# A change to a kernel

A Trainium2 kernel in raw Bass. Each change is traced through the code before it is run; then its result is given, and at the end why.

## The inputs

From the reference program:

~~~python
D_MODEL = 1024
BATCH = 1
SEQ = 256
DEPTH = 1
D_MIX = D_MODEL
ATTN_WIDTH = D_MIX // 2
HGRN_WIDTH = D_MIX - ATTN_WIDTH
ATTN_HEAD_DIM = 64
N_Q_HEADS = ATTN_WIDTH // ATTN_HEAD_DIM
N_KV_HEADS = 2
KV_WIDTH = N_KV_HEADS * ATTN_HEAD_DIM
WINDOW = 128
ATTN_BLOCK = 128
HGRN_HEAD_DIM = 128
N_HGRN_HEADS = HGRN_WIDTH // HGRN_HEAD_DIM
HGRN_CHUNK = 64
N_EXPERTS = 32
TOP_K = 4
D_EXPERT = D_MODEL
SWIGLU_LIMIT = 7.0
SWIGLU_ALPHA = 1.702
LN_EPS = 1e-5
RMS_EPS = 1e-6
DEEPNORM_ALPHA = (2.0 * DEPTH) ** 0.25
DEEPNORM_BETA = (8.0 * DEPTH) ** -0.25
IN_WIDTHS = (ATTN_WIDTH, KV_WIDTH, KV_WIDTH, HGRN_WIDTH, HGRN_WIDTH, HGRN_WIDTH, HGRN_WIDTH, HGRN_WIDTH)
IN_COLS = sum(IN_WIDTHS)
IN_SPLITS = tuple(int(c) for c in np.cumsum(IN_WIDTHS)[:-1])
kernel_name = 'hymba_swa_hgrn2_moe_encoder'
_drawn_inputs = setup_inputs
def setup_inputs(seed: int = 0) -> dict:
    key = jax.random.key(seed)
    ks = jax.random.split(key, 20)
    f32 = jnp.float32
    nrm = lambda k, shape, sc: jax.random.normal(k, shape, f32) * sc
    col_scale = jnp.concatenate([
        jnp.full((w,), sc, f32) for w, sc in zip(
            IN_WIDTHS, (1.0, 1.0, DEEPNORM_BETA, 1.0, DEEPNORM_BETA, 1.0, 1.0, 1.0))])
    return {
        'x': nrm(ks[0], (BATCH, SEQ, D_MODEL), 1.0),
        'emb_ln_g': 1.0 + nrm(ks[1], (D_MODEL,), 0.02),
        'emb_ln_b': nrm(ks[2], (D_MODEL,), 0.02),
        'w_in': nrm(ks[3], (DEPTH, D_MODEL, IN_COLS), D_MODEL ** -0.5) * col_scale,
        'attn_sink': nrm(ks[4], (DEPTH, N_Q_HEADS), 0.5),
        'hgrn_lb_logits': nrm(ks[5], (2, DEPTH + 1, HGRN_WIDTH), 0.1),
        'hgrn_norm_g': 1.0 + nrm(ks[6], (DEPTH, HGRN_WIDTH), 0.02),
        'w_out': nrm(ks[7], (DEPTH, D_MIX, D_MODEL), D_MIX ** -0.5 * DEEPNORM_BETA),
        'ln1_g': 1.0 + nrm(ks[8], (DEPTH, D_MODEL), 0.02),
        'ln1_b': nrm(ks[9], (DEPTH, D_MODEL), 0.02),
        'w_router': nrm(ks[10], (DEPTH, D_MODEL, N_EXPERTS), D_MODEL ** -0.5),
        'b_router': nrm(ks[11], (DEPTH, N_EXPERTS), 0.01),
        'w_up': nrm(ks[12], (DEPTH, N_EXPERTS, D_MODEL, 2 * D_EXPERT), D_MODEL ** -0.5),
        'b_up': nrm(ks[13], (DEPTH, N_EXPERTS, 2 * D_EXPERT), 0.01),
        'w_down': nrm(ks[14], (DEPTH, N_EXPERTS, D_EXPERT, D_MODEL), D_EXPERT ** -0.5 * DEEPNORM_BETA),
        'b_down': nrm(ks[15], (DEPTH, N_EXPERTS, D_MODEL), 0.01),
        'ln2_g': 1.0 + nrm(ks[16], (DEPTH, D_MODEL), 0.02),
        'ln2_b': nrm(ks[17], (DEPTH, D_MODEL), 0.02),
    }
def setup_inputs(seed=0):
    import zlib
    import numpy as np
    out = dict(_drawn_inputs(seed))
    spreads = {}
    factors = {'attn_sink': 4.59,
     'hgrn_norm_g': 4.64,
     'b_router': 2.935,
     'b_up': 8.0,
     'b_down': 8.0,
     'ln2_g': 2.864,
     'ln2_b': 2.874}
    for name, (base, spread) in spreads.items():
        noise = np.random.default_rng([zlib.crc32(name.encode()), seed]).standard_normal(out[name].shape)
        drawn = base * np.exp(spread * noise) if base else spread * noise
        out[name] = __import__('jax').numpy.asarray(drawn.astype(out[name].dtype))
    for name, factor in factors.items():
        out[name] = (out[name] * factor).astype(out[name].dtype)
    return out
~~~

## The kernel

This version passes the check below. Parts that the changes do not touch are left out, as marked.

~~~python
from contextlib import ExitStack
import concourse.bass as bass
from concourse import mybir
F32 = mybir.dt.float32
I32 = mybir.dt.int32
U32 = mybir.dt.uint32
ALU = mybir.AluOpType
ACT = mybir.ActivationFunctionType
AX_X = mybir.AxisListType.X
P = 128
TOPK = 4
WINDOW = 128
HG_CHUNK = 64
# ... lines 14 to 19 left out
def counted(eng, sem):
    state = {"n": 0}
    def tick(ins):
        state["n"] += 1
        ins.then_inc(sem, 1)
    def settle():
        eng.wait_ge(sem, state["n"])
    def link(ins):
        tick(ins)
        settle()
    return link, tick, settle, state
def encoder_layer(nc, x, emb_ln_g, emb_ln_b, w_in, attn_sink, hgrn_lb_logits, hgrn_norm_g, w_out,
                  ln1_g, ln1_b, w_router, b_router, w_up, b_up, w_down, b_down, ln2_g, ln2_b, out):
    D = x.shape[2]
    KT = D // P
    TT = x.shape[1] // P
    TOK = TT * P
    NE = w_router.shape[2]
    FF = w_down.shape[2]
    HQ = attn_sink.shape[1]
    DH, NG = 64, 2
    QPG = HQ // NG
    HW = hgrn_norm_g.shape[1]
    NH = HW // P
# ... lines 44 to 53 left out
    WBUF = 3
    with ExitStack() as ctx:
# ... lines 56 to 59 left out
        bank = [ctx.enter_context(nc.psum_tensor(f"bank{i}", [P, 512], F32)) for i in range(8)]
        ring = sb("ring", [P, CHUNKS, CW])
        wbuf = sb("wbuf", [P, WBUF, 4096])
# ... lines 63 to 65 left out
        hg = [dict(k=wide(8 + d * 8), C=wide(9 + d * 8), A=wide(10 + d * 8), Dl=wide(11 + d * 8),
                   qrel=wide(12 + d * 8), krel=wide(13 + d * 8), kp=wide(14 + d * 8), qe=wide(15 + d * 8))
              for d in range(2)]
        score = [wide(0), wide(1)]
# ... lines 70 to 82 left out
        hT = sb("hT", [P, KT, TOK])
# ... lines 84 to 96 left out
        ih = mixa[:, 1024:2048].rearrange("p (t n) -> p t n", t=TT)
# ... lines 98 to 100 left out
        SIDE = CHUNKS - len(side)
        va = sb("va", [P, TT, P])
        ident = sb("ident", [P, P])
# ... lines 104 to 112 left out
        normg = sb("normg", [P, HW])
        wr = sb("wr", [P, KT, NE])
        br = sb("br", [P, NE])
        sink = sb("sink", [P, HQ])
        rows = sb("rows", [32, P])
        embT = sb("embT", [P, 2, KT])
        lbt = sb("lbt", [P, 2, 2, NH])
# ... lines 120 to 143 left out
        base = sb("base", [NE, NPASS])
        plan = sb("plan", [1, NPASS + 2], I32)
# ... lines 146 to 155 stand in the diff
                 "actT_ready y_ready glu_ready sig_ready act_ready acc_ready stored dve_step act_step pool_step tail_step").split()
        s = {n: sem(n) for n in names}
        win_in = [sem(f"win_in{i}") for i in range(WBUF)]
# ... lines 159 to 162 left out
        BATCH = [(t, g) for t in range(TT) for g in range(NG)]
        def two(kind, b):
# ... lines 165 to 177 stand in the diff
        def job_is_done(eng, j):
            eng.wait_ge(s["job_done"], J[j] + 1)
        def job_is_read(eng, j):
            eng.wait_ge(job_read[J[j] % 4], J[j] // 4 + 1)
        def job_bank(j):
            return bank[J[j] % 4]
        def read(ins, j):
# ... lines 185 to 190 stand in the diff
        w_out_v = w_out[0].rearrange("(k p) n -> p k n", p=P)
        up_v = w_up[0].rearrange("e (k p) n -> e k p n", p=P)
# ... lines 193 to 196 left out
        def load_chunk(sp, e, c, aside=False):
            dst = side[c - SIDE] if aside else ring[:, c, :]
            if c < UPC:
                src = up_v[e, c] if isinstance(e, int) else up_v[bass.ds(e, 1), c].rearrange("a p n -> (a p) n")
            else:
                dst = dst.rearrange("p (a n) -> p a n", a=2)
                src = dn_v[e, c - UPC] if isinstance(e, int) else \
                    dn_v[bass.ds(e, 1), c - UPC].rearrange("o p a n -> (o p) a n")
            sp.dma_start(dst, src).then_inc(side_in[c - SIDE] if aside else chunk_in[c], 16)
        @block.sync
        def _(sp):
            for t in range(TT):
                sp.dma_start(X[:, t, :], x_v[:, t, :]).then_inc(s[f"x_in{t}"], 16)
            for g, (_, c0, w) in enumerate(GROUPS):
                if g >= WBUF:
                    sp.wait_ge(s["proj_done"], g - WBUF + 1)
# ... lines 213 to 220 stand in the diff
                             w_out_v[:, 4 * i:4 * i + 4, :]).then_inc(s["wout_in"], 16)
            sp.wait_ge(s["attn_cat"], len(BATCH))
            sp.dma_start(lnp[:, 0, :], ln1_g[0].partition_broadcast(P)).then_inc(s["ln1_in"], 16)
            sp.dma_start(lnp[:, 1, :], ln1_b[0].partition_broadcast(P)).then_inc(s["ln1_in"], 16)
            EARLY = (0, 1, 4, 6, 8, 10)
            for c in EARLY:
                load_chunk(sp, 0 if c < SIDE else 1, c)
            sp.wait_ge(s["rec_cat"], TT)
            for c in range(SIDE):
                if c not in EARLY:
                    load_chunk(sp, 0, c)
            sp.wait_ge(s["mix_half"], TT)
            sp.wait_ge(s["job_done"], J["catT", 3, 0] + 1)
            for c in range(SIDE, CHUNKS):
                load_chunk(sp, 0, c, aside=True)
            sp.wait_ge(s["zeroed"], 3)
            sp.dma_start(bup[0:NE, :], b_up[0]).then_inc(s["bias_in"], 16)
            sp.dma_start(ysb[0:NE, :], b_down[0]).then_inc(s["bias_in"], 16)
# ... lines 239 to 241 left out
            sp.wait_ge(s["x1_ready"], 2 * TT)
            sp.dma_start(lnp[:, 0, :], ln2_g[0].partition_broadcast(P)).then_inc(s["ln2_in"], 16)
            sp.dma_start(lnp[:, 1, :], ln2_b[0].partition_broadcast(P)).then_inc(s["ln2_in"], 16)
            def replaces(p, c):
                sp.wait_ge(s["chunk_used"], p * CHUNKS + c + 1)
# ... lines 247 to 261 left out
            sp.wait_ge(s["plan_ready"], 3)
# ... lines 263 to 268 left out
            for t in range(TT):
                sp.wait_ge(s["acc_ready"], t + 1)
                sp.dma_start(out_v[:, t, :], acc[:, t, :]).then_inc(s["stored"], 16)
            sp.wait_ge(s["stored"], 16 * TT)
        @block.gpsimd
        def _(pool):
            link, _, _, _ = counted(pool, s["pool_step"])
            const, _, _, _ = counted(pool, s["consts"])
# ... lines 277 to 306 left out
            job_is_done(pool, ("hT", 1, 1))
            pool.wait_ge(s["emb_in"], 32)
            for t in range(TT):
                link(g.tensor_tensor(X[:, t, :], X[:, t, :], lnp[:, 0, :], ALU.mult))
                link(g.tensor_tensor(X[:, t, :], X[:, t, :], lnp[:, 1, :], ALU.add))
# ... lines 312 to 317 stand in the diff
        CONSTS, EPS_CONSTS, IDENT_CONSTS = 12, 2, 3
        @block.scalar
        def _(act):
            a = nc.scalar
            link, tick, settle, _ = counted(act, s["act_step"])
# ... lines 323 to 332 stand in the diff
            def preload(f):
                link(a.activation(warm[:, :], epsc[:, 0:1], f))
            def turned(kind, t, i):
                job_is_done(act, (kind, t, i))
                read(a.copy(hT[:, 4 * i:4 * i + 4, t * P:(t + 1) * P],
                            job_bank((kind, t, i))[:, :].rearrange("p (k n) -> p k n", k=4)), (kind, t, i))
            act.wait_ge(s["consts"], EPS_CONSTS)
# ... lines 340 to 346 stand in the diff
                for k in range(4):
                    ins = a.activation(hT[:, k, t * P:(t + 1) * P], job_bank(("hT", t, 0))[:, k * P:(k + 1) * P],
                                       ACT.Identity, bias=embT[:, 1, k:k + 1], scale=embT[:, 0, k:k + 1])
                    if k < 3:
# ... lines 351 to 356 stand in the diff
                name = f"zf{d}"
                act.wait_ge(s["proj_done"], GI[name] + 1)
                tick(a.activation(hg[d]["k"][:, 0:512], proj_bank(name, 0)[:, :], ACT.Sigmoid))
                a.activation(hg[d]["k"][:, 512:1024], proj_bank(name, 1)[:, :], ACT.Sigmoid).then_inc(proj_read[GI[name]], 1)
            def log_gate(d):
                act.wait_ge(s["logf_ready"], d + 1)
                a.activation(hg[d]["C"], hg[d]["qe"], ACT.Ln).then_inc(s["logf_in"], 1)
            def exps(d):
                act.wait_ge(s["exps_in"], 2 * d + 1)
                a.activation(hg[d]["qrel"], hg[d]["A"], ACT.Exp).then_inc(s["k_ready"], 1)
                a.activation(hg[d]["krel"], hg[d]["A"], ACT.Exp, scale=-1.0).then_inc(s["k_ready"], 1)
                act.wait_ge(s["exps_in"], 2 * d + 2)
                a.activation(hg[d]["kp"], hg[d]["Dl"], ACT.Exp).then_inc(s["k_ready"], 1)
                a.activation(hg[d]["qe"], hg[d]["C"], ACT.Exp).then_inc(s["k_ready"], 1)
            def probs(b):
                act.wait_ge(s["mx_ready"], b + 1)
                for j in range(QPG):
                    sc = score[b % 2][:, j * TOK:(j + 1) * TOK]
                    tick(a.activation(sc, sc, ACT.Exp, bias=nm[:, b % 2, j:j + 1], scale=DH ** -0.5,
                                      accum_out=den[:, b % 2, j:j + 1]))
                settle()
                a.activation(es[:, b % 2, :], es[:, b % 2, :], ACT.Exp).then_inc(s["prob_ready"], 1)
            def probs_turned(b):
                if b >= 2:
                    job_is_done(act, ("pv", b - 2, 0))
                for h in range(2):
# ... lines 383 to 392 stand in the diff
            act.wait_ge(s["proj_done"], GI["qa"] + 1)
            tick(a.copy(qaT[:, 0:2, :].rearrange("p k n -> p (k n)"), proj_bank("qa", 0)[:, :]))
            a.copy(qaT[:, 2:4, :].rearrange("p k n -> p (k n)"), proj_bank("qa", 1)[:, :]).then_inc(proj_read[GI["qa"]], 1)
# ... lines 396 to 407 left out
            act.wait_ge(s["proj_done"], GI["ih"] + 1)
            tick(a.copy(ih[:, 0, :], proj_bank("ih", 0)[:, :]))
            a.copy(ih[:, 1, :], proj_bank("ih", 1)[:, :]).then_inc(proj_read[GI["ih"]], 1)
# ... lines 411 to 416 left out
            def cat_turned(i):
                job_is_done(act, ("catT", i, 0))
                read(a.copy(hT[:, 2 * i:2 * i + 2, :].rearrange("p k n -> p (k n)"), job_bank(("catT", i, 0))[:, :]),
                     ("catT", i, 0))
            cat_turned(0)
            cat_turned(1)
            preload(ACT.Sqrt)
            for t in range(TT):
                job_is_done(act, ("o", t, 0))
                for h in range(NH):
                    w = slice(h * P, (h + 1) * P)
                    ins = a.activation(scanm[:, t * HW + h * P:t * HW + (h + 1) * P], job_bank(("o", t, 0))[:, w], ACT.Square,
                                       accum_out=ssq[:, t, h:h + 1])
# ... lines 430 to 438 stand in the diff
            ln_std(1, 1)
            turned("x1T", 1, 0)
            preload(ACT.Exp)
            act.wait_ge(s["top_ready"], 1)
            for t in range(TT):
                a.activation(g4[:, t, :], m8[:, t, 0:TOPK], ACT.Exp, bias=nm0[:, t:t + 1],
                             accum_out=gs[:, t:t + 1]).then_inc(s["g4_ready"], 1)
            def tokens_in(p):
                act.wait_ge(s["gath_done"], p + 1)
                a.copy(xg, bank[0][:, :]).then_inc(s["xg_ready"], 1)
                act.wait_ge(s["xT_ps"], p + 1)
                a.copy(xT.rearrange("p (c i) s -> p i c s", c=2),
                       bank[1][:, :].rearrange("p (i c s) -> p i c s", i=4, c=2)).then_inc(s["xT_ready"], 1)
            def expert_pass(p, last=False):
# ... lines 453 to 459 left out
                a.copy(putT[:, :], bank[2][:, 0:TOK]).then_inc(s["put_ready"], 1)
                act.wait_ge(s["actT_ps"], p + 1)
                a.copy(actT, bank[3][:, :]).then_inc(s["actT_ready"], 1)
                tokens_in(p + 1)
                act.wait_ge(s["chunk_used"], (p + 1) * CHUNKS)
                for n in range(2):
                    a.copy(ysb[:, n * 512:(n + 1) * 512], bank[2 + n][:, :]).then_inc(s["y_ready"], 1)
# ... lines 467 to 469 left out
            act.wait_ge(s["bias_in"], 32)
# ... lines 471 to 480 left out
        def _(dve):
            v = nc.vector
            link, tick, settle, vstate = counted(dve, s["dve_step"])
            def norm_stats(src, t):
                for h in range(2):
                    tick(v.bn_stats(st[:, t, h, :], src[:, t, h * 512:(h + 1) * 512]))
                settle()
                v.bn_aggr(mv[:, t, :], st[:, t, :, :]).then_inc(s["var_ready"], 1)
            def turned(kind, t, i):
                job_is_done(dve, (kind, t, i))
                read(v.tensor_copy(hT[:, 4 * i:4 * i + 4, t * P:(t + 1) * P],
                                   job_bank((kind, t, i))[:, :].rearrange("p (k n) -> p k n", k=4)), (kind, t, i))
            for t in range(TT):
                dve.wait_ge(s[f"x_in{t}"], 16)
                norm_stats(X, t)
                dve.wait_ge(s["std_ready"], t + 1)
# ... lines 497 to 506 stand in the diff
                for k in range(4):
                    ins = v.tensor_scalar(hT[:, 4 + k, t * P:(t + 1) * P], job_bank(("hT", t, 1))[:, k * P:(k + 1) * P],
                                          embT[:, 0, 4 + k:5 + k], embT[:, 1, 4 + k:5 + k], ALU.mult, ALU.add)
                    if k < 3:
                        tick(ins)
                settle()
                read(ins, ("hT", t, 1))
            link(v.tensor_tensor(lbs[:, :, :], lbt[:, :, 0, :], lbt[:, :, 1, :], ALU.max))
            v.tensor_tensor(lbe[:, :, :, :], lbt[:, :, :, :],
                            lbs[:, :, :].unsqueeze(2).broadcast_to([P, 2, 2, NH]), ALU.subtract).then_inc(s["lbm_ready"], 1)
            dve.wait_ge(s["consts"], CONSTS)
# ... lines 518 to 524 left out
            dve.wait_ge(s["proj_done"], GI["kv"] + 1)
            dve.wait_ge(s["zeroed"], 1)
# ... lines 527 to 529 left out
                    tick(v.tensor_copy(kpad[r, g, o, :], proj_bank("kv", 0)[r, g * TOK:(g + 1) * TOK]))
            tick(v.tensor_copy(va[:, :, :], proj_bank("kv", 1)[:, 0:TOK].rearrange("p (t n) -> p t n", t=TT)))
            settle()
            dve.sem_inc(proj_read[GI["kv"]], 1)
# ... lines 534 to 553 left out
                v.tensor_tensor(cseq(B["Dl"]), C3[:, :, last:last + 1].broadcast_to(shape), C3,
                                ALU.subtract).then_inc(s["exps_in"], 1)
            def q_in():
                dve.wait_ge(s["proj_done"], GI["qh"] + 1)
                tick(v.tensor_copy(qhT[:, 0:512], proj_bank("qh", 0)[:, :]))
                tick(v.tensor_copy(qhT[:, 512:1024], proj_bank("qh", 1)[:, :]))
                settle()
                dve.sem_inc(proj_read[GI["qh"]], 1)
            def scaled(d):
# ... lines 563 to 566 left out
                v.tensor_tensor(B["kp"], B["kp"], B["k"], ALU.mult).then_inc(s["kpT_ready"], 1)
# ... lines 568 to 572 left out
            def scores(b):
# ... lines 574 to 576 left out
                for h in range(2):
                    job_is_done(dve, ("score", b, h))
                    for q in range(2):
                        head = g * QPG + 2 * h + q
                        slope = 2.0 ** (-8.0 * (head + 1) / HQ)
                        ins = v.scalar_tensor_tensor(
# ... lines 583 to 596 left out
            def mixed(b):
                t, g = BATCH[b]
                dve.wait_ge(s["prob_ready"], b + 1)
# ... lines 600 to 607 left out
                dve.sem_inc(s["attn_cat"], 1)
                dve.sem_inc(job_read[J["pv", b, 0] % 4], 1)
# ... lines 610 to 615 left out
            def states(d, i):
# ... lines 617 to 620 left out
                else:
                    job_is_read(dve, ("kv", d, i - 1))
                    for h in range(NH):
                        w = slice(h * P, (h + 1) * P)
                        ins = v.scalar_tensor_tensor(out=S(d, i)[:, w], in0=S(d, i - 1)[:, w],
# ... lines 626 to 630 left out
            dve.wait_ge(s["par_in"], 64)
# ... lines 632 to 648 left out
            for t in range(TT):
                dve.wait_ge(s["zg_sig"], t + 1)
                link(v.tensor_tensor(gz[:, t, :], gz[:, t, :], proj_bank("zg", t)[:, :], ALU.mult))
                link(v.tensor_tensor(gz[:, t, :], gz[:, t, :], normg[:, :], ALU.mult))
            dve.sem_inc(proj_read[GI["zg"]], 1)
# ... lines 654 to 656 left out
            for t in range(TT):
                dve.wait_ge(s["rms_std"], t + 1)
                link(v.reciprocal(rr[:, t, :], rr[:, t, :]))
                for h in range(NH):
                    tick(v.scalar_tensor_tensor(
                        out=cat[:, t, HQ * DH + h * P:HQ * DH + (h + 1) * P],
                        in0=job_bank(("o", t, 0))[:, h * P:(h + 1) * P],
                        scalar=rr[:, t, h:h + 1], in1=gz[:, t, h * P:(h + 1) * P], op0=ALU.mult, op1=ALU.mult))
# ... lines 665 to 673 stand in the diff
                link(v.tensor_tensor(lg[:, t, :], bank[4 + t][:, 0:NE], br[:, :], ALU.add))
                link(v.max(m8[:, t, :], lg[:, t, :]))
                tick(v.max_index(i8[:, t, :], m8[:, t, :], lg[:, t, :]))
            for t in range(TT):
                for n in range(2):
                    dve.wait_ge(s["mix_done"], 2 * t + n + 1)
                    w = slice(n * 512, n * 512 + 512)
                    tick(v.scalar_tensor_tensor(out=X[:, t, w], in0=X[:, t, w], scalar=DEEP_ALPHA,
                                                in1=bank[4 + 2 * t + n][:, :], op0=ALU.mult, op1=ALU.add))
                settle()
                norm_stats(X, t)
                dve.wait_ge(s["var_ready"], TT + t + 1)
                dve.wait_ge(s["ln1_in"], 32)
                for n in range(2):
# ... lines 688 to 694 left out
                    v.scalar_tensor_tensor(out=X[:, t, w], in0=X[:, t, w], scalar=rstd[:, t:t + 1],
                                           in1=lnp[:, 1, w], op0=ALU.mult, op1=ALU.add).then_inc(s["x1_ready"], 1)
# ... lines 697 to 718 left out
            v.tensor_copy(bsel[:, :], ident[:, 0:1].broadcast_to([P, SLOTS])).then_inc(s["picked"], 1)
# ... lines 720 to 799 left out
            _, t3, s3, tail = counted(dve, s["tail_step"])
            dve.wait_ge(s["ln2_in"], 32)
# ... lines 802 to 807 left out
            for t in range(TT):
                dve.wait_ge(s["var_ready"], 2 * TT + t + 1)
                for n in range(2):
                    w = slice(n * 512, n * 512 + 512)
# ... lines 812 to 818 left out
        @block.tensor
        def _(pe):
# ... lines 821 to 836 stand in the diff
                        pe.wait_ge(proj_read[g - 2], 1)
# ... lines 838 to 843 stand in the diff
                elif name == "kv":
                    for gr in range(NG):
                        for k in range(KT):
                            for o in range(2):
                                mm(proj_bank(name, 0)[o * DH:(o + 1) * DH, gr * TOK:(gr + 1) * TOK],
                                   wv[:, k, gr * DH:(gr + 1) * DH], hT[:, k, :], start=(k == 0), stop=(k == KT - 1))
                    for t in range(TT):
                        for k in range(KT):
                            ins = mm(proj_bank(name, 1)[:, t * P:(t + 1) * P], hT[:, k, t * P:(t + 1) * P],
                                     wv[:, k, P:2 * P], start=(k == 0), stop=(k == KT - 1))
                else:
                    for t in ((part_,) if name == "zg" else range(TT)):
                        for k in range(KT):
# ... lines 857 to 859 left out
            def mix_out(t, part_):
                if part_ == 0:
                    pe.wait_ge(proj_read[GI["zg" if t == 0 else "ih"]], 1)
                    pe.wait_ge(s["wout_in"], 32)
                for i in ((0, 1), (2 + t,))[part_]:
                    job_is_read(pe, ("catT", i, 0))
                for n in range(2):
# ... lines 867 to 870 left out
                    if part_ == 1:
                        ins.then_inc(s["mix_done"], 1)
                if part_ == 0:
                    ins.then_inc(s["mix_half"], 1)
            def recur(o, t):
# ... lines 876 to 880 left out
                for h in range(NH):
                    w = slice(h * P, (h + 1) * P)
                    aT = [hg[d]["A"].rearrange("p (t h n) -> p t h n", t=TT, h=NH)[:, t, h, :] for d in range(2)]
# ... lines 884 to 891 left out
            for step in STEPS:
# ... lines 893 to 900 left out
                if kind == "mix":
                    mix_out(d, i)
                    continue
                if kind == "logit":
                    for hh in range(2):
                        job_is_read(pe, ("x1T", d, hh))
                    for k in range(KT):
                        ins = mm(bank[4 + d][:, 0:NE], hT[:, k, d * P:(d + 1) * P], wr[:, k, :],
                                 start=(k == 0), stop=(k == KT - 1))
                    ins.then_inc(s["logit_done"], 1)
                    continue
# ... lines 912 to 917 stand in the diff
                elif kind == "x1T":
                    pe.wait_ge(s["x1_ready"], 2 * d + i + 1)
                    ins = turn(b, X, [(d, 4 * i + k) for k in range(4)])
                elif kind == "catT":
                    if d < 2:
                        pe.wait_ge(s["attn_cat"], len(BATCH))
                        ins = turn(b, cat, [(t, 2 * d + k) for k in range(2) for t in range(TT)])
                    else:
                        pe.wait_ge(s["rec_cat"], d - 1)
                        ins = turn(b, cat, [(d - 2, 4 + k) for k in range(4)])
                elif kind == "score":
                    if step == ("score", 0, 0):
                        pe.wait_ge(proj_read[GI["qa"]], 1)
                        pe.wait_ge(proj_read[GI["kv"]], 1)
# ... lines 932 to 936 left out
                elif kind == "pT":
                    pe.wait_ge(s["prob_ready"], d + 1)
# ... lines 939 to 942 left out
                elif kind == "pv":
# ... lines 944 to 946 left out
                    for q in range(QPG):
                        for kt in range(TT):
                            ins = mm(b[:, q * DH:(q + 1) * DH],
                                     probT[d % 2][:, q * TOK + kt * P:q * TOK + (kt + 1) * P],
                                     va[:, kt, g * DH:(g + 1) * DH], start=(kt == 0), stop=(kt == TT - 1))
                elif kind == "kpT":
                    pe.wait_ge(s["kpT_ready"], d + 1)
                    for h in range(NH):
                        ins = tr(b[:, h * P:(h + 1) * P], hg[d]["kp"][:, h * TOK + i * P:h * TOK + (i + 1) * P], ident[:, :])
                elif kind == "aT":
                    pe.wait_ge(s["aT_ready"], 2 * d + 2)
                    for h in range(NH):
                        w = slice(h * TOK + i * P, h * TOK + (i + 1) * P)
                        ins = mm(b[:, h * P:(h + 1) * P], hg[d]["krel"][:, w], hg[d]["qrel"][:, w], start=True, stop=True)
                elif kind == "kv":
# ... lines 962 to 975 stand in the diff
            mm(bank[6][:, NE:2 * NE], ones[:, :], mask[:, 0, :], start=True, stop=False)
            mm(bank[6][:, NE:2 * NE], below[:, :], mask[:, 1, :], start=False, stop=True)
            for t in range(TT):
                ins = mm(bank[7][0:NE, 0:1], mask[:, t, :], ones[:, 0:1], start=(t == 0), stop=(t == TT - 1))
            ins.then_inc(s["rank_done"], 1)
            def places():
                pe.wait_ge(s["gate_ready"], 1)
                pe.wait_ge(s["ex_ready"], 1)
                for t in range(TT):
                    tr(bank[5][0:NE, t * P:(t + 1) * P], key[:, t, :], ident[:, :])
                    tr(bank[5][0:NE, TOK + t * P:TOK + (t + 1) * P], gate[:, t, :], ident[:, :])
                mm(bank[7][0:NE, 1:2], below[0:NE, 0:NE], cnt[:, 4:5], start=True, stop=True).then_inc(s["route_done"], 1)
            def passes():
# ... lines 989 to 996 left out
                mm(bank[4][0:1, NPASS:NPASS + 1], cnt[:, 4:5], ones[0:NE, 0:1], start=True, stop=True).then_inc(s["plan_ps"], 1)
# ... lines 998 to 1019 left out
            def hidden(p):
                pe.wait_ge(s["xT_ready"], p + 1)
                for k in range(KT):
# ... lines 1023 to 1028 left out
                    if k == 0:
                        if isinstance(p, int) and p == 0:
                            places()
                            pe.wait_ge(s["bias_in"], 32)
# ... lines 1033 to 1038 left out
            def expert_pass(p, last=False):
# ... lines 1040 to 1056 left out
                for i in range(DNC):
                    if last and i == DNC - 1:
                        pe.wait_ge(s["scat_read"], 4 * p + 5)
                        for q in range(4):
                            mm(bank[4 + q][:, :], ident[:, :], acc[:, q // 2, (q % 2) * 512:(q % 2 + 1) * 512],
                               start=True, stop=False)
                    wk = weights(p, UPC + i)
                    for n in range(2):
                        for c in range(2):
                            ins = mm(bank[2 + n][c * SLOTS:(c + 1) * SLOTS, :], actT[:, i * P + c * SLOTS:i * P + (c + 1) * SLOTS],
                                     wk[:, c * D + n * 512:c * D + (n + 1) * 512],
                                     start=(i == 0), stop=(i == DNC - 1))
                    ins.then_inc(s["chunk_used"], 1)
                    if i == 1:
                        gather_turned(p + 1)
# ... lines 1072 to 1081 stand in the diff
                pe.sem_inc(chunk_in[c], 32)
            npass = pe.value_load(plan[0:1, NPASS:NPASS + 1], min_val=NE, max_val=NPASS - 1)
            last_pass = pe.value_load(plan[0:1, NPASS + 1:NPASS + 2], min_val=NE - 1, max_val=NPASS - 2)
# ... lines 1085 to 1090 left out
_INS = ['x', 'emb_ln_g', 'emb_ln_b', 'w_in', 'attn_sink', 'hgrn_lb_logits', 'hgrn_norm_g', 'w_out', 'ln1_g', 'ln1_b',
        'w_router', 'b_router', 'w_up', 'b_up', 'w_down', 'b_down', 'ln2_g', 'ln2_b']
# ... lines 1093 to 1111 left out
~~~

## The check

Each version is built for the chip and then run in the instruction-level simulator with its race detector on. The run must end, and the outputs must be finite and agree with the reference within bounds. A version can fail by a data race, a semaphore race, a deadlock, NaN or inf, wrong values, a read of memory that it has not written, or a refusal by the build. The simulator fills memory that was never written with NaN and refuses most reads of bytes that still belong to an earlier tile.

## Change 1, to the kernel above

~~~diff
--- before.py
+++ after.py
@@ -146,10 +146,10 @@
         xg = dist[:, :, :].rearrange("p t n -> p (t n)")
         bsel = sb("bsel", [P, SLOTS])
         putT = sb("putT", [P, TOK])
-        names = ("x_in0 x_in1 emb_in rows_in ln1_in ln2_in par_in wout_in bias_in zeroed consts h_ready  "
+        names = ("x_in0 x_in1 emb_in first_in rows_in ln1_in ln2_in par_in wout_in bias_in zeroed consts h_ready  "
                  "lb_ps proj_done job_done  logf_ready logf_in exps_in k_ready rms_sum "
                  "var_ready std_ready qh_ready qa_ready kv_ready ih_ready zg_sig gz_ready score_ready mx_ready "
-                 "prob_ready sink_ready attn_cat rec_cat sq_ready rms_in rms_std mix_half mix_done h_scaled hT_params x1_ready "
+                 "prob_ready sink_ready attn_cat rec_cat sq_ready rms_in rms_std mix_half pad_ready mix_done h_scaled hT_params x1_ready "
                  "logit_done top_ready g4_ready mask_ready gate_ready rank_done ex_ready route_done "
                  "key_ready sel_ready plan_ps plan_ready lbm_ready lb_exp kpT_ready aT_ready S_ready "
                  "chunk_used picked put_ps gath_done xg_ready xT_ps actT_ps scat_done scat_read put_ready xT_ready "
@@ -165,13 +165,13 @@
             return [(kind, b, 0), (kind, b, 1)]
         STEPS = [("hT", t, i) for t in range(TT) for i in range(2)]
         STEPS += [("proj", "qa", 0), ("proj", "kv", 0), ("proj", "zf0", 0)] + two("score", 0) + two("score", 1)
-        STEPS += [("proj", "zf1", 0)] + two("pT", 0) + [("pv", 0, 0)] + two("score", 2)
-        STEPS += [("proj", "qh", 0)] + two("pT", 1) + [("pv", 1, 0)] + two("score", 3)
-        STEPS += [("proj", "ih", 0)] + two("pT", 2) + [("pv", 2, 0)] + two("kpT", 0) + two("kpT", 1)
-        STEPS += [("proj", "zg", 0)] + two("aT", 0) + two("aT", 1) + two("pT", 3) + [("pv", 3, 0)]
-        STEPS += [("proj", "zg", 1)] + [("catT", 0, 0), ("catT", 1, 0), ("kv", 0, 0), ("kv", 1, 0), ("mix", 0, 0)]
-        STEPS += [("kv", 0, 1), ("kv", 1, 1), ("kv", 0, 2), ("kv", 1, 2), ("mix", 1, 0), ("o", 0, 0), ("o", 1, 0)]
-        STEPS += [("catT", 2, 0), ("mix", 0, 1), ("catT", 3, 0), ("mix", 1, 1)]
+        STEPS += [("proj", "zf1", 0)] + two("pT", 0) + two("score", 2) + [("pv", 0, 0)]
+        STEPS += [("proj", "qh", 0)] + two("pT", 1) + two("score", 3) + [("pv", 1, 0)]
+        STEPS += [("proj", "ih", 0)] + two("pT", 2) + two("kpT", 0) + [("pv", 2, 0)] + two("kpT", 1)
+        STEPS += [("proj", "zg", 0)] + two("aT", 0) + two("aT", 1) + two("pT", 3)
+        STEPS += [("proj", "zg", 1), ("pv", 3, 0), ("kv", 0, 0), ("kv", 1, 0), ("catT", 0, 0), ("catT", 1, 0)]
+        STEPS += [("kv", 0, 1), ("kv", 1, 1), ("mix", 0, 0), ("kv", 0, 2), ("kv", 1, 2), ("mix", 1, 0)]
+        STEPS += [("o", 0, 0), ("o", 1, 0), ("catT", 2, 0), ("mix", 0, 1), ("catT", 3, 0), ("mix", 1, 1)]
         STEPS += two("x1T", 0) + [("logit", 0, 0)] + two("x1T", 1) + [("logit", 1, 0)]
         jobs = [x for x in STEPS if x[0] not in ("proj", "mix", "logit")]
         J = {j: n for n, j in enumerate(jobs)}
@@ -185,6 +185,8 @@
             ins.then_inc(job_read[J[j] % 4], 1)
         def proj_bank(name, i):
             return bank[4 + 2 * (GI[name] % 2) + i]
+        def kpt(d, o):
+            return hg[d][("Dl", "kp")[o]].rearrange("p (t n) -> p t n", t=TT)
         def chunk_of(d, i):
             return i if d == 0 else NC - 1 - i
         w_in_v = w_in[0].rearrange("(k p) n -> p k n", p=P)
@@ -213,8 +215,13 @@
                 if g == 1:
                     for i, v in enumerate((emb_ln_g, emb_ln_b)):
                         sp.dma_start(lnp[:, i, :], v.partition_broadcast(P)).then_inc(s["emb_in"], 16)
-                sp.dma_start(wbuf[:, g % WBUF, 0:KT * w].rearrange("p (k n) -> p k n", k=KT),
-                             w_in_v[:, :, c0:c0 + w]).then_inc(win_in[g % WBUF], 16)
+                dst = wbuf[:, g % WBUF, 0:KT * w].rearrange("p (k n) -> p k n", k=KT)
+                if g == 0:
+                    h = w // 2
+                    sp.dma_start(dst[:, :, 0:h], w_in_v[:, :, c0:c0 + h]).then_inc(s["first_in"], 16)
+                    sp.dma_start(dst[:, :, h:w], w_in_v[:, :, c0 + h:c0 + w]).then_inc(win_in[0], 16)
+                else:
+                    sp.dma_start(dst, w_in_v[:, :, c0:c0 + w]).then_inc(win_in[g % WBUF], 16)
             for i in range(2):
                 sp.wait_ge(s["proj_done"], 5 + i)
                 sp.dma_start(wbuf[:, 1 + i, :].rearrange("p (k n) -> p k n", k=4),
@@ -312,6 +319,11 @@
             pool.sem_inc(s["h_scaled"], 1)
             zero, _, _, _ = counted(pool, s["zeroed"])
             zero(g.memset(kpad, 0.0))
+            padded, _, _, _ = counted(pool, s["pad_ready"])
+            for d in range(2):
+                job_is_done(pool, ("kpT", d, TT - 1))
+                for o in range(2):
+                    padded(g.memset(kpt(d, o)[(1 - o) * HG_CHUNK:(2 - o) * HG_CHUNK, :, :], 0.0))
             pool.wait_ge(s["proj_done"], len(GROUPS) + 1)
             zero(g.memset(bup, 0.0))
             zero(g.memset(ysb, 0.0))
@@ -323,10 +335,6 @@
             act.dma_start(rows[0:16, :], hgrn_lb_logits.rearrange("d i (h p) -> (d i h) p", p=P)).then_inc(s["rows_in"], 16)
             act.dma_start(rows[16:24, :], emb_ln_g.rearrange("(k p) -> k p", p=P)).then_inc(s["rows_in"], 16)
             act.dma_start(rows[24:32, :], emb_ln_b.rearrange("(k p) -> k p", p=P)).then_inc(s["rows_in"], 16)
-            act.dma_start(sink[:, :], attn_sink[0].partition_broadcast(P)).then_inc(s["par_in"], 16)
-            act.dma_start(normg[:, :], hgrn_norm_g[0].partition_broadcast(P)).then_inc(s["par_in"], 16)
-            act.dma_start(wr[:, :, :], w_router[0].rearrange("(k p) n -> p k n", p=P)).then_inc(s["par_in"], 16)
-            act.dma_start(br[:, :], b_router[0].partition_broadcast(P)).then_inc(s["par_in"], 16)
             def ln_std(n, t):
                 act.wait_ge(s["var_ready"], 2 * n + t + 1)
                 a.activation(rstd[:, t:t + 1], mv[:, t, 1:2], ACT.Sqrt, bias=epsc[:, 0:1]).then_inc(s["std_ready"], 1)
@@ -340,7 +348,6 @@
             preload(ACT.Sqrt)
             for t in range(TT):
                 ln_std(0, t)
-            preload(ACT.Exp)
             act.wait_ge(s["hT_params"], 1)
             for t in range(TT):
                 job_is_done(act, ("hT", t, 0))
@@ -351,6 +358,11 @@
                         tick(ins)
                 settle()
                 read(ins, ("hT", t, 0))
+            preload(ACT.Exp)
+            act.dma_start(sink[:, :], attn_sink[0].partition_broadcast(P)).then_inc(s["par_in"], 16)
+            act.dma_start(normg[:, :], hgrn_norm_g[0].partition_broadcast(P)).then_inc(s["par_in"], 16)
+            act.dma_start(wr[:, :, :], w_router[0].rearrange("(k p) n -> p k n", p=P)).then_inc(s["par_in"], 16)
+            act.dma_start(br[:, :], b_router[0].partition_broadcast(P)).then_inc(s["par_in"], 16)
             act.wait_ge(s["lbm_ready"], 1)
             a.activation(lbe[:, :, :, :], lbe[:, :, :, :], ACT.Exp).then_inc(s["lb_exp"], 1)
             def sig_gate(d):
@@ -383,10 +395,15 @@
                     job_is_done(act, ("pT", b, h))
                     read(a.copy(probT[b % 2][:, h * 512:(h + 1) * 512], job_bank(("pT", b, h))[:, :]), ("pT", b, h))
             def k_turned(d):
+                job_is_done(act, ("kpT", d, TT - 1))
                 for t in range(TT):
-                    job_is_done(act, ("kpT", d, t))
-                    read(a.copy(hg[d]["Dl"].rearrange("p (t n) -> p t n", t=TT)[:, t, :], job_bank(("kpT", d, t))[:, :]),
-                         ("kpT", d, t))
+                    for o in range(2):
+                        r = slice(o * HG_CHUNK, (o + 1) * HG_CHUNK)
+                        ins = a.copy(kpt(d, o)[r, t, :], job_bank(("kpT", d, t))[r, :])
+                        if o == 0:
+                            tick(ins)
+                    settle()
+                    read(ins, ("kpT", d, t))
             def sig_out(t):
                 act.wait_ge(s["proj_done"], GI["zg"] + 1 + t)
                 a.activation(gz[:, t, :], proj_bank("zg", t)[:, :], ACT.Sigmoid).then_inc(s["zg_sig"], 1)
@@ -430,9 +447,9 @@
                     tick(ins)
                 settle()
                 a.activation(rr[:, t, :], ssq[:, t, :], ACT.Sqrt, bias=epsc[:, 1:2], scale=1.0 / P).then_inc(s["rms_std"], 1)
-            job_is_done(act, ("catT", 3, 0))
-            read(a.copy(hT[:, 4:8, P:2 * P], job_bank(("catT", 3, 0))[:, :].rearrange("p (k n) -> p k n", k=4)),
-                 ("catT", 3, 0))
+            job_is_done(act, ("catT", 2, 0))
+            read(a.copy(hT[:, 4:8, 0:P], job_bank(("catT", 2, 0))[:, :].rearrange("p (k n) -> p k n", k=4)),
+                 ("catT", 2, 0))
             ln_std(1, 0)
             turned("x1T", 0, 0)
             turned("x1T", 0, 1)
@@ -497,10 +514,9 @@
                 link(v.reciprocal(rstd[:, t:t + 1], rstd[:, t:t + 1]))
                 v.tensor_scalar(X[:, t, :], X[:, t, :], mv[:, t, 0:1], rstd[:, t:t + 1], ALU.subtract,
                                 ALU.mult).then_inc(s["h_ready"], 1)
-                if t == 0:
-                    dve.wait_ge(s["lb_ps"], 1)
-                    tick(v.tensor_copy(lbt[:, :, :, :], bank[7][:, 0:16].rearrange("p (d i h) -> p d i h", d=2, i=2)))
-                    v.tensor_copy(embT[:, :, :], bank[7][:, 16:32].rearrange("p (m k) -> p m k", m=2)).then_inc(s["hT_params"], 1)
+            dve.wait_ge(s["lb_ps"], 1)
+            v.tensor_copy(embT[:, :, :], bank[7][:, 16:32].rearrange("p (m k) -> p m k", m=2)).then_inc(s["hT_params"], 1)
+            tick(v.tensor_copy(lbt[:, :, :, :], bank[7][:, 0:16].rearrange("p (d i h) -> p d i h", d=2, i=2)))
             dve.wait_ge(s["hT_params"], 1)
             for t in range(TT):
                 job_is_done(dve, ("hT", t, 1))
@@ -665,9 +681,9 @@
                 settle()
                 dve.sem_inc(s["rec_cat"], 1)
                 dve.sem_inc(job_read[J["o", t, 0] % 4], 1)
-            job_is_done(dve, ("catT", 2, 0))
-            read(v.tensor_copy(hT[:, 4:8, 0:P], job_bank(("catT", 2, 0))[:, :].rearrange("p (k n) -> p k n", k=4)),
-                 ("catT", 2, 0))
+            job_is_done(dve, ("catT", 3, 0))
+            read(v.tensor_copy(hT[:, 4:8, P:2 * P], job_bank(("catT", 3, 0))[:, :].rearrange("p (k n) -> p k n", k=4)),
+                 ("catT", 3, 0))
             dve.wait_ge(s["h_scaled"], 1)
             def logits(t):
                 dve.wait_ge(s["logit_done"], t + 1)
@@ -821,16 +837,21 @@
             mm = nc.tensor.matmul
             tr = nc.tensor.transpose
             pe.wait_ge(s["consts"], IDENT_CONSTS)
-            pe.wait_ge(s["rows_in"], 48)
-            tr(bank[7][:, 0:32], rows[:, :], ident[0:32, 0:32]).then_inc(s["lb_ps"], 1)
             def turn(b, src, tiles):
                 for n, (t, k) in enumerate(tiles):
                     ins = tr(b[:, n * P:(n + 1) * P], src[:, t, k * P:(k + 1) * P], ident[:, :])
                 return ins
+            def keep_warm(b, n):
+                for _ in range(n):
+                    mm(b[:, 0:P], ident[:, :], ident[:, :], start=True, stop=True)
+            WARM = {("hT", 0, 0): 14, ("x1T", 1, 0): 3, ("x1T", 1, 1): 4, ("catT", 2, 0): 3, ("catT", 3, 0): 3}
             def project(name, part_):
                 g, w = GI[name], GROUPS[GI[name]][2]
                 if part_ == 0:
-                    pe.wait_ge(win_in[g % WBUF], 16 * (g // WBUF + 1))
+                    if g == 0:
+                        pe.wait_ge(s["first_in"], 16)
+                    else:
+                        pe.wait_ge(win_in[g % WBUF], 16 * (g // WBUF + 1))
                     if g == 1:
                         pe.wait_ge(s["lbm_ready"], 1)
                     if g >= 2:
@@ -838,6 +859,8 @@
                 wv = wbuf[:, g % WBUF, 0:KT * w].rearrange("p (k n) -> p k n", k=KT)
                 if name in ("zf0", "zf1", "qh", "qa"):
                     for c in range(4):
+                        if g == 0 and c == 2:
+                            pe.wait_ge(win_in[0], 16)
                         for k in range(KT):
                             ins = mm(proj_bank(name, c // 2)[:, (c % 2) * TOK:(c % 2 + 1) * TOK],
                                      wv[:, k, c * P:(c + 1) * P], hT[:, k, :], start=(k == 0), stop=(k == KT - 1))
@@ -912,6 +935,10 @@
                 b = job_bank(step)
                 if J[step] >= 4:
                     pe.wait_ge(job_read[J[step] % 4], J[step] // 4)
+                keep_warm(b, WARM.get(step, 0))
+                if step == ("hT", 1, 0):
+                    pe.wait_ge(s["rows_in"], 48)
+                    tr(bank[7][:, 0:32], rows[:, :], ident[0:32, 0:32]).then_inc(s["lb_ps"], 1)
                 if kind == "hT":
                     pe.wait_ge(s["h_ready"], d + 1)
                     ins = turn(b, X, [(d, 4 * i + k) for k in range(4)])
@@ -962,14 +989,14 @@
                     c = chunk_of(d, i)
                     job_is_read(pe, ("kpT", d, c // 2))
                     pe.wait_ge(proj_read[GI["ih"]], 1)
-                    r = slice(HG_CHUNK * (c % 2), HG_CHUNK * (c % 2) + HG_CHUNK)
-                    kpt = hg[d]["Dl"].rearrange("p (t n) -> p t n", t=TT)
+                    pe.wait_ge(s["pad_ready"], 2 * d + 2)
                     for h in range(NH):
                         w = slice(h * P, (h + 1) * P)
-                        ins = mm(b[:, w], kpt[r, c // 2, w], ih[r, c // 2, w], start=True, stop=True)
+                        ins = mm(b[:, w], kpt(d, c % 2)[:, c // 2, w], ih[:, c // 2, w], start=True, stop=True)
                 elif kind == "o":
                     ins = recur(b, d)
                 ins.then_inc(s["job_done"], 1)
+            keep_warm(bank[6], 8)
             pe.wait_ge(s["mask_ready"], 1)
             pe.wait_ge(s["consts"], CONSTS)
             mm(bank[6][:, 0:NE], below[:, :], mask[:, 0, :], start=True, stop=True)
@@ -1072,10 +1099,13 @@
             for t in range(TT):
                 for hh in range(2):
                     job_is_read(pe, ("x1T", t, hh))
+            keep_warm(bank[0], 5)
             pe.wait_ge(s["picked"], TT + 1)
             gather()
             pe.sem_inc(s["put_ps"], 1)
+            keep_warm(bank[1], 3)
             gather_turned(0)
+            keep_warm(bank[0], 3)
             for p in range(3):
                 expert_pass(p)
             for c in range(SIDE, CHUNKS):
~~~

### Trace

**Step 1. Hunks in order.**
- Names: adds semaphores `first_in`, `pad_ready`.
- STEPS: `pv` moves later, `kpT 0` ahead of `pv 2`, `kv` ahead of `catT`; job indices and banks 0–3 shift.
- `kpt(d, o)` helper: views of `hg[d]["Dl"]` and `hg[d]["kp"]`.
- SP: group 0 weights split into two DMAs (`first_in`, `win_in[0]`).
- Pool: four half-height memsets counted on `pad_ready`.
- ACT: four `par_in` DMAs and `preload(ACT.Exp)` move after the hT copies.
- `k_turned`: copies halves into `Dl` and `kp`.
- ACT and DVE swap `catT 2` and `catT 3`.
- DVE: `embT`, `lbt` copies move after the norm loop, order swapped.
- PE: `rows` transpose moves to step `("hT",1,0)`; `keep_warm` matmuls; group 0 waits; `kv` contracts over 128 partitions.

**Step 2. New job numbers.** hT 0–3, score0 4–5, score1 6–7, pT0 8–9, score2 10–11, pv0 12, pT1 13–14, score3 15–16, pv1 17, pT2 18–19, kpT0 20–21, pv2 22, kpT1 23–24, aT 25–28, pT3 29–30, pv3 31, kv(0,0) 32, kv(1,0) 33, catT0 34, catT1 35, kv 36–39, o 40–41, catT2 42, catT3 43, x1T 44–47. Banks and counts all derive from `J`, and job n waits for job n-4 read, so each `job_read` count remains ordered.

**Step 3. Does the order deadlock?**
- Job 14 needs job 10 read, by `scores(2)`. If `mixed(0)` precedes that on DVE, it needs pv0 (12), issued before 14.
- Job 16 needs job 12, read by `mixed(0)`; 19 needs 15, read by `scores(3)`. If `mixed(1)` comes first, pv1 (17) is already issued.
- Job 21 needs 17 read, by `mixed(1)`. Job 24 needs 20 read, by `k_turned(0)`, which now waits for job 21, already issued. Job 27 needs 23, read by `k_turned(1)`, which waits for 24, issued earlier.
- Job 35 needs 31, `mixed(3)`; 38 needs 34, `cat_turned(0)`; 42 needs 38 and 43 needs 39.

One dependency remains open: kpT0 needs `kpT_ready` from `scaled(0)`, and pv2 now follows it. If DVE ran `mixed(2)` before `scaled(0)`, PE and DVE would block. The DVE call list is in left-out lines 632–648, so no finding can rest on it.

**Step 4. Group 0 weights.** w = 512 for `qa`, h = 256. Chunks c = 0, 1 read columns 0–255 after `first_in` 16; c = 2, 3 read 256–511 after `pe.wait_ge(win_in[0], 16)`. Can group 3's increment of `win_in[0]` meet that wait? Its DMA waits for `proj_done` 1, which follows the wait. Each semaphore has one DMA in flight.

**Step 5. Rows, embT and lbt.** PE issues hT(0,0), hT(0,1), then the bank 7 transpose, then waits for `h_ready` 2. DVE posts `h_ready` 2 before waiting on `lb_ps`, so no cycle. `embT` is guarded by `hT_params` for both ACT and DVE. `lbt` is ticked; its first reader is the `lbs` link, after `settle()` in the hT loop, whose count includes the tick. Could group 1 overwrite bank 7 during the reads? `pe.wait_ge(s["lbm_ready"], 1)` comes after both.

**Step 6. Moved parameter DMAs.** DVE waits `par_in` 64 at line 626. ACT reaches the DMAs after `hT_params` and the hT jobs, neither of which depends on line 626. The four destinations have no printed reader before it. Moving the Exp preload changes only `warm`.

**Step 7. The padded k operand.** o = 0: ACT writes `Dl` rows 0–63, Pool zeros 64–127. o = 1: ACT writes `kp` rows 64–127, Pool zeros 0–63. The regions are disjoint and cover all 128 rows.

Is `kp` still being read? PE's kpT transposes read it; both writers first wait for `job_is_done(..., ("kpT", d, TT - 1))`, counts 22 and 25, which cover both t. `Dl`'s Exp read precedes `kpT_ready`, hence those jobs. The memset operand is SBUF, legal for Pool, and starts at partition 0 or 64. ACT may read PSUM.

PE waits `pad_ready` 2*d+2: 2 then 4, matching two memsets per direction, and `job_is_read` for the copies. Pool cannot block this: its next wait on another engine is `proj_done`, after the pads, and its earlier ones on other engines concern hT and `emb_in`.

In `k_turned` the o = 0 copy is ticked and o = 1 carries the read increment. The Trainium skill's PSUM page calls ScalarE's queue strict FIFO, but FIFO issue alone is not completion. `settle()` precedes only the ACT instructions that follow, although `read(ins)` attaches to the earlier o = 1 copy. PE sees o = 0 through that increment. For t = 0 PE may proceed on it, yet the two copies run on one in-order engine, and a later copy's completion carrying an earlier one is the relation that the printed hT copies rest on too. The skill states no contrary behaviour; a small doubt stays.

**Step 8. kv value.** For d = 1, i = 0: c = 3, o = 1, t = 1. The stationary rows 0–63 are zero, rows 64–127 are the chunk; the moving `ih[:, 1, w]` is wholly written before `proj_read[GI["ih"]]`. Zero times finite adds nothing, so the product equals the old one. The last, d = 1, i = 2, gives c = 1, `kp`, t = 0: consistent.

**Step 9. Early ring loads.** SP overwrites EARLY chunks after `attn_cat` 4. That needs pv3, issued after aT0 and aT1, so the PE reads of `qrel` and `krel` and of the probability tiles have ended. If a ring chunk holds two wide tiles (w is 1024 and an up chunk 2048), `Dl` and `kp` sit in chunks 5, 7, 9 and 11, outside EARLY; those load after `rec_cat`, hence after kv. The layout lines are left out, but the sizes agree.

**Step 10. catT swap.** ACT writes `hT[:, 4:8, 0:P]`, DVE `hT[:, 4:8, P:2P]`. mix(0,1) waits for job 42 read and mix(1,1) for 43. ACT needs `rec_cat` 1 through PE, which DVE posts after `rms_std`, already incremented by ACT. DVE waits for catT3 after both `rec_cat` increments. No loop.

**Step 11. keep_warm.** Inside STEPS it follows the job bank's `job_read` wait and PE overwrites the same columns with a fresh start. `bank[6]`: mix(1,1)'s data were consumed before `x1_ready` 4, waited for by x1T(1,1). `bank[0]` and `bank[1]`: x1T reads were waited for. The final `bank[0]` burst follows `gather_turned(0)`, which must have `xg` to transpose; its wait is left out, and ACT posts `xg_ready` after reading bank 0. No accumulation group stands open in bank 0 there in printed lines.

**Step 12. Weighing.** Nothing printed yields a failure. The riskiest new access is writing `kp` while kpT reads it, closed by `job_is_done(act, ("kpT", d, TT - 1))` and its Pool twin. Residual risks are DVE's hidden call order against kpT0 before pv2, then hidden waits around `keep_warm`. The forecast is a pass.

Verdict before the run: it passes the check (chance of passing: 80 in 100).

### Result

The version passed the check.

## Why change 1 passed

A near version failed with a semaphore race:

~~~text
SemaphoreRace: PE (I-1239) waits for semaphore $181 win_in0 >= 16, which can be met by SP (I-54) (incremented it to 16) and also by SP (I-55) (incremented it to 32): on hardware the wait may pass after either.
~~~

From that version to this one (the hunks that bear on the fault; 9 others are left out):

~~~diff
--- before.py
+++ after.py
@@ -147,8 +147,8 @@
         bsel = sb("bsel", [P, SLOTS])
         putT = sb("putT", [P, TOK])
-        names = ("x_in0 x_in1 emb_in rows_in ln1_in ln2_in par_in wout_in bias_in zeroed consts h_ready  "
+        names = ("x_in0 x_in1 emb_in first_in rows_in ln1_in ln2_in par_in wout_in bias_in zeroed consts h_ready  "
                  "lb_ps proj_done job_done  logf_ready logf_in exps_in k_ready rms_sum "
                  "var_ready std_ready qh_ready qa_ready kv_ready ih_ready zg_sig gz_ready score_ready mx_ready "
-                 "prob_ready sink_ready attn_cat rec_cat sq_ready rms_in rms_std mix_half mix_done h_scaled hT_params x1_ready "
+                 "prob_ready sink_ready attn_cat rec_cat sq_ready rms_in rms_std mix_half pad_ready mix_done h_scaled hT_params x1_ready "
                  "logit_done top_ready g4_ready mask_ready gate_ready rank_done ex_ready route_done "
                  "key_ready sel_ready plan_ps plan_ready lbm_ready lb_exp kpT_ready aT_ready S_ready "
@@ -214,8 +216,11 @@
                     for i, v in enumerate((emb_ln_g, emb_ln_b)):
                         sp.dma_start(lnp[:, i, :], v.partition_broadcast(P)).then_inc(s["emb_in"], 16)
-                for c in range(0, w, w // (2 if g == 0 else 1)):
-                    e = c + w // (2 if g == 0 else 1)
-                    sp.dma_start(wbuf[:, g % WBUF, 0:KT * w].rearrange("p (k n) -> p k n", k=KT)[:, :, c:e],
-                                 w_in_v[:, :, c0 + c:c0 + e]).then_inc(win_in[g % WBUF], 16)
+                dst = wbuf[:, g % WBUF, 0:KT * w].rearrange("p (k n) -> p k n", k=KT)
+                if g == 0:
+                    h = w // 2
+                    sp.dma_start(dst[:, :, 0:h], w_in_v[:, :, c0:c0 + h]).then_inc(s["first_in"], 16)
+                    sp.dma_start(dst[:, :, h:w], w_in_v[:, :, c0 + h:c0 + w]).then_inc(win_in[0], 16)
+                else:
+                    sp.dma_start(dst, w_in_v[:, :, c0:c0 + w]).then_inc(win_in[g % WBUF], 16)
             for i in range(2):
                 sp.wait_ge(s["proj_done"], 5 + i)
@@ -827,8 +842,15 @@
                     ins = tr(b[:, n * P:(n + 1) * P], src[:, t, k * P:(k + 1) * P], ident[:, :])
                 return ins
+            def keep_warm(b, n):
+                for _ in range(n):
+                    mm(b[:, 0:P], ident[:, :], ident[:, :], start=True, stop=True)
+            WARM = {("hT", 0, 0): 14, ("x1T", 1, 0): 3, ("x1T", 1, 1): 4, ("catT", 2, 0): 3, ("catT", 3, 0): 3}
             def project(name, part_):
                 g, w = GI[name], GROUPS[GI[name]][2]
                 if part_ == 0:
-                    pe.wait_ge(win_in[g % WBUF], 16 * (g // WBUF + 1 + (g > 0 and g % WBUF == 0)))
+                    if g == 0:
+                        pe.wait_ge(s["first_in"], 16)
+                    else:
+                        pe.wait_ge(win_in[g % WBUF], 16 * (g // WBUF + 1))
                     if g == 1:
                         pe.wait_ge(s["lbm_ready"], 1)
@@ -839,5 +861,5 @@
                     for c in range(4):
                         if g == 0 and c == 2:
-                            pe.wait_ge(win_in[0], 32)
+                            pe.wait_ge(win_in[0], 16)
                         for k in range(KT):
                             ins = mm(proj_bank(name, c // 2)[:, (c % 2) * TOK:(c % 2 + 1) * TOK],
~~~

The change splits group 0's weight load into two DMAs, and PE starts projecting `qa` when only the first half is due. That early start is the place most easily broken.

In the near version both halves incremented `win_in[g % WBUF]`, and PE's first wait came to 16*(0 + 1 + 0) = 16. The message reports this: `win_in0 >= 16` can be met by I-54 or by I-55, so the wait says nothing about which half is in `wbuf`. The rule is in the message. The DMA skill page agrees: two DMAs in flight on one semaphore can fill each other's count, so a wait for one of them alone cannot use a semaphore that both increment while neither is ordered after the other.

Here the first half goes to `s["first_in"]` and the second to `win_in[0]`. `pe.wait_ge(s["first_in"], 16)` has one source, and `pe.wait_ge(win_in[0], 16)` stands before chunk 2, at column 256, where the second half begins. Group 3 returns to `win_in[0]` only after `sp.wait_ge(s["proj_done"], g - WBUF + 1)` reaches 1, so the wait for 16 is unambiguous; group 3's own wait is for 32, where the near version needed 48.

The padded `kv` operand also holds: `pad_ready` 2 and 4 count two memsets per direction, and both writers of `kp` wait for `("kpT", d, TT - 1)`.

The trace in hindsight. Step 4 decided it: two semaphores, one DMA in flight on each, and group 3 held back by `proj_done`. Step 6 misplaces the `par_in` wait: it follows left-out lines 626 to 630, so it is line 631, not 626; the argument is unaffected. Step 11 speaks of a `job_read` wait before every warm burst in STEPS, but `("hT", 0, 0)` is job 0 and `if J[step] >= 4` makes no wait there; none is needed for the first job of its bank. Recounted: job numbers 0 to 47, `job_done` 22 and 25, `pad_ready` 2 and 4, `x1_ready` 4, and chunks 5, 7, 9, 11 for `Dl` and `kp` under the trace's assumption.

The pass settles, for the simulator only, the open order of `mixed(2)` against `scaled(0)` in step 3, the o = 0 copy seen through the o = 1 increment in step 7, and the unseen wait before the last `bank[0]` burst in step 11. Steps 3, 9 and 11 rested partly on left-out lines. Chip behaviour: not run.

To carry over. When one load is split into two DMAs so that its reader can start on the first half, check that each half has its own semaphore, or that the second half's increment is ordered after the first half's or after the first wait, and that the second wait stands before the first column of the second half. Check also that the next user of either semaphore is ordered after those waits or after the increments that they count.
